# A change to a kernel

A Trainium2 kernel in raw Bass. Each change is traced through the code before it is run; then its result is given, and at the end why.

## The inputs

From the reference program:

~~~python
D_MODEL = 1024
BATCH = 1
SEQ = 256
DEPTH = 1
DEC_BATCH = 8
DEC_SEQ = 8
PAST_LEN = 2048
PAGE_SIZE = 128
HEAD_DIM = 64
MIX_WIDTH = D_MODEL
CONV_CH = MIX_WIDTH // 4
CONV_K = 31
NSA_HEADS = MIX_WIDTH // 2 // HEAD_DIM
NSA_KV_HEADS = max(1, NSA_HEADS // 4)
GQA_GROUP = NSA_HEADS // NSA_KV_HEADS
CMP_BLOCK = 64
SEL_BLOCK = 64
N_SEL = 16
WINDOW = 512
Q_BLOCK = 64
FORCE_SCORE = 1e4
RET_HEADS = MIX_WIDTH // 4 // HEAD_DIM
RET_CHUNK = 128
N_EXPERTS = 32
TOP_K = 4
D_FF = D_MODEL
SWIGLU_LIMIT = 7.0
SWIGLU_ALPHA = 1.702
MOE_BLOCK = 128
PLE_DIM = 256
DEEPNORM_ALPHA = (2 * DEPTH) ** 0.25
DEEPNORM_BETA = (8 * DEPTH) ** -0.25
LN_EPS = 1e-5
NEG_INF = -1e30
TINY = 1e-30
COL_CONV = 2 * CONV_CH
COL_Q = NSA_HEADS * HEAD_DIM
COL_KV = 6 * NSA_KV_HEADS * HEAD_DIM
COL_GATE = 3 * NSA_HEADS
COL_RET = 4 * RET_HEADS * HEAD_DIM
IN_COLS = COL_CONV + COL_Q + COL_KV + COL_GATE + COL_RET
kernel_name = 'hybrid_conv_nsa_retention_moe_decoder_step'
~~~

The reference program's inputs, by name, type and shape:

~~~text
x_prompt: float32 [1, 256, 1024]
x_sample: float32 [8, 8, 1024]
p_prompt: float32 [1, 1, 256, 256]
p_sample: float32 [1, 8, 8, 256]
cache_nsa_kv: float32 [1, 160, 128, 4, 2, 64]
cache_win_kv: float32 [1, 8, 512, 2, 2, 64]
state_ret: float32 [1, 8, 4, 64, 64]
state_conv: float32 [1, 8, 30, 256]
page_table: int32 [8, 16]
w_in: float32 [1, 1024, 2840]
w_out: float32 [1, 1024, 1024]
conv_w: float32 [1, 31, 256]
conv_b: float32 [1, 256]
conv_ln_g: float32 [1, 256]
conv_ln_b: float32 [1, 256]
ret_norm_g: float32 [1, 256]
ln1_g: float32 [1, 1024]
ln1_b: float32 [1, 1024]
w_router: float32 [1, 1024, 32]
b_router: float32 [1, 32]
w_up: float32 [1, 32, 1024, 2048]
b_up: float32 [1, 32, 2048]
w_down: float32 [1, 32, 1024, 1024]
b_down: float32 [1, 32, 1024]
w_ple: float32 [1, 256, 1024]
w_plg: float32 [1, 1024, 1024]
ln2_g: float32 [1, 1024]
ln2_b: float32 [1, 1024]
~~~

## The kernel

This version passes the check below. Parts that the changes do not touch are left out, as marked.

~~~python
import math
F = 4
D, NPR, NB, TS = 1024, 256, 8, 8
NSM = NB * TS
NT = NPR + NSM
KT = D // 128
HD, HEADS, KV, GQ = 64, 8, 2, 4
PAST, PAGE = 2048, 128
NPG = PAST // PAGE
WIN = 512
RH, CC, CK = 4, 256, 31
NE, TOPK, FF, PLE = 32, 4, 1024, 256
CAP = 64
ROUNDS = NT // CAP
ALPHA = 2 ** 0.25
EPS, TINY, NEG = 1e-5, 1e-30, -1e30
LIMIT, SALPHA = 7.0, 1.702
MT = [128, 128, 64]
TQ, TCK, TSK, TWK, TRQ, TRK, TA, TG, TCV, TSV, TWV, TGATE, TRV, TRG = 0, 4, 5, 6, 7, 9, 11, 13, 15, 16, 17, 18, 19, 21
NTILE = 23
def const_layout():
    sizes = dict(ident=128, lower=128, ones=128, headsum=128, iota64=64, iota32=32, kdec=RH, kdec_s=RH,
                 cdec=2, cdec_s=2, bmask=NB, tabwin=WIN, tabsel=WIN, chunkbase=4, tabnew=4 * 128,
                 tabcmp=32, pick=4 * 128, headmask=24, distp=384, distcmp=2 * 4)
    late = dict(dmask=RH * 128, dmask_s=RH * 64, qdec=2 * 128, qmask=2 * NB * 64)
    out, ends = {}, []
    for group in (sizes, late):
        at = 0
        for k, n in group.items():
            out[k] = (at, n)
            at += n
        ends.append(at)
    return out, ends[0], ends[1], set(late)
def constants():
# ... lines 35 to 37 left out
    def put(name, a):
        a = np.asarray(a, np.float64).reshape(a.shape[0], -1)
        o, w = lay[name]
        c = retention if name in late else early
        assert a.shape[1] == w, (name, a.shape, w)
        c[:a.shape[0], o:o + w] = a.astype(np.float32)
# ... lines 44 to 47 left out
    r = p
    b2, g, i, t = r // 64, r // 32 % 2, r // 8 % 4, r % 8
    put("headsum", ((b2[:, None] == b2) & (g[:, None] == g) & (t[:, None] == t)) * 1.0)
    put("iota64", np.tile(np.arange(64.0), (128, 1)))
    put("iota32", np.tile(np.arange(32.0), (128, 1)))
    lg = np.log1p(-np.exp2(-5.0 - np.arange(RH)))
    d = p[None, :] - p[:, None]
    put("dmask", np.stack([np.where(d >= 0, np.exp(lg[h] * np.maximum(d, 0)), 0) for h in range(RH)], 1))
    q = np.arange(64)
    ds = q[None, :] - q[:, None]
# ... lines 58 to 75 left out
    for k in range(4):
        ok = (q[None, :] // 8 == (2 * k + b2)[:, None]) & ((q % 8)[None, :] <= t[:, None])
        new.append(np.tile(np.where(ok, -slope[:, None] * (t[:, None] - (q % 8)[None, :]), NEG), (1, 2)))
# ... lines 79 to 116 left out
def build(nc, A, O):
# ... lines 118 to 121 left out
    ALU, ACT, AX = mybir.AluOpType, mybir.ActivationFunctionType, mybir.AxisListType.X
    MUL, ADD, SUB, MAXOP = ALU.mult, ALU.add, ALU.subtract, ALU.max
    JOB = jobs()
    LAY, NCONST, NLATE, LATE = const_layout()
    TE, VE, SE, GE = nc.tensor, nc.vector, nc.scalar, nc.gpsimd
    ctx = ExitStack()
    with ctx:
        def sem(name):
            return ctx.enter_context(nc.semaphore(name))
        def many(name, n):
            return [sem(f"{name}{k}") for k in range(n)]
        SIZE = 52960
        arena = ctx.enter_context(nc.sbuf_tensor("arena", [128, SIZE], f32))
        page_ids = ctx.enter_context(nc.sbuf_tensor("page_ids", [1, NB * NPG], i32))
        items_i = ctx.enter_context(nc.sbuf_tensor("items_i", [1, 1], i32))
        top_i = ctx.enter_context(nc.sbuf_tensor("top_i", [128, 3, 8], u32))
        conv_w = ctx.enter_context(nc.sbuf_tensor("conv_w", [128, 2, CK + 1], f32))
        psum = ctx.enter_context(nc.psum_tensor("psum", [128, 8, 512], f32))
        def split(a, dims):
            if len(dims) == 1:
                return a
            names = "abcd"[:len(dims)]
            return a.rearrange(f"p ({' '.join(names)}) -> p {' '.join(names)}",
                               **{x: d for x, d in zip(names, dims)})
        class Cut:
            def __init__(self, at, end):
                self.at, self.end = at, end
            def take(self, *dims):
                a = arena[:, self.at:self.at + math.prod(dims)]
                self.at += math.prod(dims)
                assert self.at <= self.end, (dims, self.at, self.end)
                return split(a, dims)
        SLOT = 2048
        U0 = 12 * SLOT
        C0 = U0 + NTILE * NT
# ... lines 157 to 167 left out
        uT = Cut(U0, C0).take(NTILE, NT)
        early_sb = arena[:, C0:C0 + NCONST]
        def const(name, *dims):
            o, n = LAY[name]
            return split((late_sb if name in LATE else early_sb)[:, o:o + n], dims or (n,))
        ident, ones = const("ident"), const("ones")
        rc = Cut(R0, M0)
        kvR = rc.take(3, 6, 128)
        gateR = rc.take(3, 24)
        rvR, rgR, rkR = rc.take(3, 256), rc.take(3, 256), rc.take(3, 256)
# ... lines 178 to 183 left out
        PT = xc.take(22, 128)
# ... lines 185 to 196 left out
        gsig, gs, gtmp = sm.take(3, 24), sm.take(4, 3), split(PT[:, 0, 0:96], (4, 24))
# ... lines 198 to 203 left out
        S, Qbd, Vnew = su.take(2688), su.take(NB, 64), su.take(128)
# ... lines 205 to 207 left out
        retR, convR, sig = ru.take(3, 256), ru.take(3, 256), ru.take(3, 256)
# ... lines 209 to 213 left out
        ec = Cut(X0, SIZE)
        wr, br, pT = ec.take(KT, NE), ec.take(NE), ec.take(2, NT)
        bup = ec.take(NE, 16)
        NI = ROUNDS * NE
        rank_all, gate_all = ec.take(3, NI + 8), ec.take(3, NI + 8)
        Mk, G = ec.take(3, NE), ec.take(3, NE)
        lg, etmp, top8, idxf, g4 = ec.take(NE), ec.take(NE), ec.take(8), ec.take(8), ec.take(8)
        r1 = ec.take(8)
        stats2, mv2, rstd2 = ec.take(2, 6), ec.take(2), ec.take(1)
        P, PG, PGT = ec.take(3, CAP), ec.take(3, 128), ec.take(384)
        xg, hu, y = ec.take(KT, CAP), ec.take(2 * FF), ec.take(D)
        gg, uu, ee, act_sb = ec.take(8, CAP), ec.take(8, CAP), ec.take(8, CAP), ec.take(8, CAP)
        bdn = hu[:, 0:D]
        sg = hu[:, D:2 * D]
        GTs = y[:, 0:NT]
        assert ec.at <= SIZE
        bank_full, bank_free = many("bank_full", 8), many("bank_free", 8)
# ... lines 231 to 233 left out
        sin_in, xrow_in, ln1_in, ln2_in, moe_in = sem("sin_in"), sem("xrow_in"), sem("ln1_in"), sem("ln2_in"), sem("moe_in")
        vnew_in = sem("vnew_in")
        conv_e, conv_ready = sem("conv_e"), sem("conv_ready")
        gate_e, gsig_ready, qbd_ready = sem("gate_e"), sem("gsig_ready"), sem("qbd_ready")
        means_ready, cmp_max, cmp_exp, pcm_ready = sem("means_ready"), sem("cmp_max"), sem("cmp_exp"), sem("pcm_ready")
        pgc_ready = sem("pgc_ready")
        s_max, s_exp, s_fac, s_scaled = sem("s_max"), sem("s_exp"), sem("s_fac"), sem("s_scaled")
# ... lines 241 to 243 left out
        ret_e, ret_done, convn_in, conv_sig, mix_ready = sem("ret_e"), sem("ret_done"), sem("convn_in"), sem("conv_sig"), sem("mix_ready")
# ... lines 245 to 248 left out
        P_ready, PG_ready, gathered, xg_ready = sem("P_ready"), sem("PG_ready"), sem("gathered"), sem("xg_ready")
        up_done, hu_ready, PG_turned, PGT_ready = sem("up_done"), sem("hu_ready"), sem("PG_turned"), sem("PGT_ready")
        hu_turned, g_ready, e_ready, act_ready = sem("hu_turned"), sem("g_ready"), sem("e_ready"), sem("act_ready")
# ... lines 252 to 255 left out
        def bank(job):
            return JOB[job] % 8
        def ps(job):
            return psum[:, bank(job), :]
        def full(eng, job):
            eng.wait_ge(bank_full[bank(job)], JOB[job] // 8 + 1)
        def freed(eng, job):
            eng.wait_ge(bank_free[bank(job)], JOB[job] // 8 + 1)
        def open_bank(pe, job):
            if JOB[job] >= 8:
                pe.wait_ge(bank_free[bank(job)], JOB[job] // 8)
        def steps(eng, s, start=0):
            n = [0]
            def seen(ins):
                n[0] += 1
                ins.then_inc(s, 1)
                eng.wait_ge(s, start + n[0])
            seen.count = n
            return seen
        CONV_STEPS = 2 * 2 * (1 + 2 * (CK - 1))
        NSLOPE = [-(2.0 ** -(hh + 1)) for hh in range(HEADS)]
# ... lines 277 to 281 left out
            def tile_load(j):
                if j >= 4:
                    full(sp, ("proj", j - 4))
                sp.dma_start(w_in[:, j % 4], A["w_in"][j]).then_inc(w_in_here[j % 4], 16)
            def batch_load(b):
                if b >= 3:
                    full(sp, ("o", (b - 3) // 2))
                with sp.Fori(0, NPG) as k:
                    page = sp.value_load(page_ids[0:1, bass.ds(k + b * NPG, 1)], min_val=0, max_val=A["pages"].shape[0] - 1)
                    dst = wslot[:, (b % 3) * 4:(b % 3) * 4 + 4, :].rearrange("p a b -> p (a b)")
                    sp.dma_start(dst[:, bass.ds(k * 512, 512)],
                                 A["pages"][bass.ds(page, 1), :, :].rearrange("a p n -> (a p) n")).then_inc(kv_here[b % 3], 16)
                sp.dma_start(win[:, b % 3], A["windows"][b]).then_inc(kv_here[b % 3], 16)
# ... lines 295 to 326 left out
            def weights(e, c):
                if c < 8:
                    src = up[e, c] if isinstance(e, int) else up[bass.ds(e, 1), c].rearrange("e p n -> (e p) n")
                    return sp.dma_start(wslot[:, c], src).then_inc(w_here[c], 16)
                dst = wslot[:, c].rearrange("p (a n) -> p a n", a=2)
                src = down[e, c - 8] if isinstance(e, int) else down[bass.ds(e, 1), c - 8].rearrange("e p a n -> (e p) a n")
                return sp.dma_start(dst, src).then_inc(w_here[c], 16)
# ... lines 334 to 343 left out
            def item_loads(i, e):
                for c in range(12):
                    if c == 7:
                        sp.wait_ge(up_done, i * 4)
                    else:
                        sp.wait_ge(w_used[c], i)
                    weights(e, c)
# ... lines 351 to 359 left out
        def _(pe):
            def mm(out, lhsT, rhs, start, stop):
                return TE.matmul(out, lhsT, rhs, start=start, stop=stop, skip_group_check=True)
            def turn(out, in_):
                return TE.transpose(out, in_, ident[0:in_.shape[0], 0:in_.shape[0]])
            def close(ins, job):
                ins.then_inc(bank_full[bank(job)], 1)
            def tok(m):
                return slice(m * 128, m * 128 + MT[m])
# ... lines 369 to 379 left out
            for m in range(3):
                for what, tiles in (("rowsA", (TCK, TCV, TSK, TSV)), ("rowsB", (TWK, TWV, TGATE)),
# ... lines 382 to 384 left out
                    for n, t in enumerate(tiles):
                        K = 24 if t == TGATE else 128
                        last = turn(ps(job)[0:MT[m], n * 128:n * 128 + K], uT[0:K, t, tok(m)])
                    close(last, job)
            open_bank(pe, ("gates",))
            pe.wait_ge(gsig_ready, 2)
            for p in range(4):
                last = mm(ps(("gates",))[:, 24 * p:24 * p + 24], const("pick", 4, 128)[0:64, p], gsig[0:64, 2], True, True)
            close(last, ("gates",))
            pe.wait_ge(qbd_ready, 1)
            for p in range(4):
                slot = [(2 * p + b2) % 3 for b2 in range(2)]
# ... lines 397 to 411 left out
                close(mm(ps(job)[:, 0:32], const("headsum"), pcm, True, True), job)
# ... lines 413 to 459 left out
            def prompt_scores(qi, hh):
                i, g = hh % 4, hh // 4
                gp = slice(g * 64, g * 64 + 64)
                Kq = 128 * (qi + 1)
                job = ("ps", qi, hh)
                open_bank(pe, job)
                q = uT[gp, TQ + i, qi * 128:qi * 128 + 128]
                mm(ps(job)[:, 0:Kq], q, uT[gp, TSK, 0:Kq], True, True)
                close(mm(ps(job)[:, 256:256 + Kq], q, uT[gp, TWK, 0:Kq], True, True), job)
# ... lines 469 to 516 left out
            def head(hh):
                return slice((hh % 2) * 64, (hh % 2) * 64 + 64)
            for c in range(3):
                M = MT[c]
# ... lines 521 to 648 left out
            def gather(i1):
                pe.wait_ge(P_ready, i1)
                for k in range(KT):
                    for m in range(3):
                        last = mm(psum[:, 6, k * CAP:(k + 1) * CAP], h[0:MT[m], m, k * 128:k * 128 + 128],
                                  P[0:MT[m], m], m == 0, m == 2)
                last.then_inc(gathered, 1)
            def scatter(i):
                pe.wait_ge(y_ready, i + 1)
                pe.wait_ge(PGT_ready, i + 1)
                for n in range(6):
                    m, c = n // 2, n % 2
                    if n >= 2:
                        pe.wait_ge(added, i * 6 + (n - 1))
                    mm(psum[:, 6 + c, :], PGT[0:CAP, m * 128:m * 128 + 128], y[0:CAP, c * 512:c * 512 + 512], True, True)\
                        .then_inc(scattered, 1)
# ... lines 665 to 668 left out
            with pe.Fori(0, ROUNDS) as r:
                with pe.If(n_items > r * NE):
                    with pe.Fori(0, NE) as e:
# ... lines 672 to 685 left out
                            last = turn(psum[:, 7, tok(m)], PG[0:MT[m], m])
                        last.then_inc(PG_turned, 1)
                        pe.wait_ge(hu_ready, i * 4 + 4)
                        gather(i + 2)
                        for s in range(2):
                            for j in range(8):
                                cols = hu[0:CAP, 2 * j * 128 + s:2 * (j + 1) * 128:2]
                                last = turn(psum[:, 4 + s, j * CAP:(j + 1) * CAP], cols)
                        last.then_inc(hu_turned, 1)
                        pe.wait_ge(act_ready, i + 1)
                        for j in range(8):
                            if j % 2 == 0:
                                pe.wait_ge(w_here[8 + j // 2], i * 16 + 16)
                            for c in range(2):
                                at = (j % 2) * D + c * 512
# ... lines 701 to 705 left out
        def _(act):
            seen = steps(act, act_step)
            def root(n, v):
                act.wait_ge(var_ready, n + 1)
                SE.activation(v, v, ACT.Sqrt).then_inc(std_ready, 1)
            def take(job, *pairs):
                full(act, job)
                for dst, src in pairs:
                    last = SE.activation(dst, src, ACT.Copy)
                last.then_inc(bank_free[bank(job)], 1)
# ... lines 716 to 719 left out
            for j in range(0, NTILE, 2):
                full(act, ("proj", j))
                scale = 0.125 if j in (TQ, TQ + 1, TQ + 2, TQ + 3, TRK, TRK + 1) else 1.0
                SE.activation(uT[:, j], ps(("proj", j))[:, 0:NT], ACT.Copy, scale=scale).then_inc(bank_free[bank(("proj", j))], 1)
            freed(act, ("proj", TG))
            freed(act, ("proj", TG + 1))
            SE.activation(uT[:, TG:TG + 2], uT[:, TG:TG + 2], ACT.Exp, scale=-1.0).then_inc(conv_e, 1)
            for m in range(3):
                M = MT[m]
                b = ps(("rowsB", m))
                take(("rowsB", m), (kvR[0:M, m, 4:6], b[0:M, 0:256].rearrange("p (a b) -> p a b", a=2)),
                     (gateR[0:M, m], b[0:M, 256:280]))
                freed(act, ("rowsB", m))
                SE.activation(gsig[0:M, m], gateR[0:M, m], ACT.Exp, scale=-1.0).then_inc(gate_e, 1)
                take(("rowsD", m), (rkR[0:M, m], ps(("rowsD", m))[0:M, 0:256]))
            freed(act, ("rowsA", 2))
            full(act, ("rowsD", 2))
# ... lines 737 to 758 left out
                def soften(n):
                    for b2 in range(2):
                        act.wait_ge(p_max, 2 * n + b2 + 1)
                        Kq = 128 * (n // 8 + 1)
                        SE.activation(Sp[:, n % 4, b2, 0:Kq], Sp[:, n % 4, b2, 0:Kq], ACT.Exp, bias=nmxp[:, n % 4, b2:b2 + 1],
                                      accum_out=sump[:, n % 4, b2:b2 + 1]).then_inc(p_exp, 1)
                def scale_p(n):
                    act.wait_ge(p_fac, n + 1)
                    Kq = 128 * (n // 8 + 1)
                    seen(SE.activation(Sp[:, n % 4, 0, 0:Kq], Sp[:, n % 4, 0, 0:Kq], ACT.Copy, scale=facp[:, n % 4, 0:1]))
                    SE.activation(Sp[:, n % 4, 1, 0:Kq], Sp[:, n % 4, 1, 0:Kq], ACT.Copy, scale=facp[:, n % 4, 1:2]).then_inc(p_scaled, 1)
# ... lines 770 to 781 left out
                        soften(qi * 8 + 2 * i + 3)
            full(act, ("po", 1, 3))
            freed(act, ("rowsC", 2))
            SE.activation(sig[:, 0:2], rgR[:, 0:2], ACT.Exp, scale=-1.0).then_inc(ret_e, 1)
            SE.activation(sig[0:64, 2], rgR[0:64, 2], ACT.Exp, scale=-1.0).then_inc(ret_e, 1)
            for m in range(3):
                root(m, rstd[0:MT[m]])
            for m in range(3):
                root(3 + m, rstd[0:MT[m], 0:1])
            for m in range(3):
                act.wait_ge(convn_in, m + 1)
                M = MT[m]
                SE.activation(sig[0:M, m], convR[0:M, m], ACT.Exp, scale=-1.0).then_inc(conv_sig, 1)
            for m in range(3):
                root(6 + m, rstd2[0:MT[m]])
            for m in range(3):
                M = MT[m]
                act.wait_ge(top_ready, m + 1)
                SE.activation(g4[0:M, 0:4], top8[0:M, 0:4], ACT.Exp, bias=r1[0:M, 0:1], accum_out=r1[0:M, 1:2]).then_inc(top_exp, 1)
            for m in range(3):
                M = MT[m]
                for c in range(2):
                    job = ("plg", m, c)
                    full(act, job)
                    if m or c:
                        freed(act, ("ple", m, 0) if c else ("ple", m - 1, 1))
                    SE.activation(sg[0:M, 0:512], ps(job)[0:M], ACT.Exp, scale=-1.0).then_inc(bank_free[bank(job)], 1)
            def gathered_copy(i1):
                act.wait_ge(gathered, i1)
                SE.activation(xg, psum[:, 6, :].rearrange("p (k n) -> p k n", k=KT), ACT.Copy).then_inc(xg_ready, 1)
            gathered_copy(1)
            act.wait_ge(items_ready, 1)
            n_items = act.value_load(items_i[0:1, 0:1], min_val=NE, max_val=NI)
            with act.Fori(0, ROUNDS) as r:
                with act.If(n_items > r * NE):
                    with act.Fori(0, NE) as e:
                        i = r * NE + e
                        for n in range(4):
                            act.wait_ge(up_done, i * 4 + (n + 1))
                            SE.activation(hu[0:CAP, n * 512:n * 512 + 512], psum[0:CAP, n, :], ACT.Copy).then_inc(hu_ready, 1)
                        act.wait_ge(PG_turned, i + 1)
                        SE.activation(PGT[0:CAP, 0:NT], psum[0:CAP, 7, 0:NT], ACT.Copy).then_inc(PGT_ready, 1)
                        act.wait_ge(g_ready, i + 1)
                        SE.activation(ee, gg, ACT.Exp, scale=-SALPHA).then_inc(e_ready, 1)
                        gathered_copy(i + 2)
                        act.wait_ge(w_used[11], i + 1)
                        SE.activation(y[0:CAP].rearrange("p (c n) -> p c n", c=2), psum[0:CAP, 4:6, :], ACT.Copy).then_inc(y_ready, 1)
            for m in range(3):
                root(9 + m, rstd2[0:MT[m]])
        @block.vector
        def _(dve):
            seen = steps(dve, dve_step)
            def take(job, *pairs):
                full(dve, job)
                for dst, src in pairs:
                    last = VE.tensor_copy(dst, src)
                last.then_inc(bank_free[bank(job)], 1)
                freed(dve, job)
            def sigmoid_of(e):
                seen(VE.tensor_scalar(e, e, 1.0, None, ADD))
                seen(VE.reciprocal(e, e))
            roots = [0]
            def inverse_root(seen, out, var):
                roots[0] += 1
                VE.tensor_scalar(out, var, EPS, None, ADD).then_inc(var_ready, 1)
                dve.wait_ge(std_ready, roots[0])
                seen(VE.reciprocal(out, out))
            def normed(seen, src, dst, n, width, mvt, stt, rs):
                for k in range(n):
                    w = width // n
                    seen(VE.bn_stats(stt[:, k], src[:, k * w:(k + 1) * w]))
                seen(VE.bn_aggr(mvt, stt[:, 0:n]))
                inverse_root(seen, rs, mvt[:, 1:2])
                seen(VE.tensor_scalar(dst, src, mvt[:, 0:1], rs, SUB, MUL))
# ... lines 856 to 858 left out
            for j in range(1, NTILE, 2):
                full(dve, ("proj", j))
                scale = 0.125 if j in (TQ, TQ + 1, TQ + 2, TQ + 3, TRK, TRK + 1) else 1.0
                VE.tensor_scalar(uT[:, j], ps(("proj", j))[:, 0:NT], scale, None, MUL).then_inc(bank_free[bank(("proj", j))], 1)
            seen(VE.memset(score[:, 0:1], 1e4))
            seen(VE.memset(score[:, 31:33], 1e4))
            dve.wait_ge(conv_e, 1)
            sigmoid_of(uT[:, TG:TG + 2])
            freed(dve, ("proj", TA))
            freed(dve, ("proj", TA + 1))
            dve.wait_ge(conv_in, 48)
# ... lines 870 to 874 left out
            for m in range(3):
                M = MT[m]
                a, c = ps(("rowsA", m)), ps(("rowsC", m))
                take(("rowsA", m), (kvR[0:M, m, 0:4], a[0:M].rearrange("p (a b) -> p a b", a=4)))
                take(("rowsC", m), (rvR[0:M, m], c[0:M, 0:256]), (rgR[0:M, m], c[0:M, 256:512]))
            dve.wait_ge(gate_e, 3)
            seen(VE.tensor_scalar(gsig[:, 0:2], gsig[:, 0:2], 1.0, None, ADD))
            seen(VE.tensor_scalar(gsig[0:64, 2], gsig[0:64, 2], 1.0, None, ADD))
            VE.reciprocal(gsig[:, 0:2], gsig[:, 0:2]).then_inc(gsig_ready, 1)
            VE.reciprocal(gsig[0:64, 2], gsig[0:64, 2]).then_inc(gsig_ready, 1)
            for kind, t in enumerate((TCK, TCV)):
                seen(VE.tensor_reduce(cmp_p[:, kind], uT[:, t, 0:NPR].rearrange("p (n s) -> p n s", s=64), AX, ADD))
            VE.tensor_scalar(cmp_p, cmp_p, 1.0 / 64, None, MUL).then_inc(pmean_ready, 1)
# ... lines 888 to 993 left out
            def prompt_factor(n):
                qi, hh = n // 8, (n % 8) // 2 + 4 * (n % 2)
                dve.wait_ge(p_exp, 2 * n + 2)
                f = facp[:, n % 4]
                seen(VE.tensor_scalar(f, sump[:, n % 4], TINY, None, MAXOP))
                seen(VE.reciprocal(f, f))
                VE.tensor_tensor(f, f, gsig[:, qi, 3 * hh + 1:3 * hh + 3], MUL).then_inc(p_fac, 1)
# ... lines 1001 to 1039 left out
            def heads(a):
                return a.rearrange("p (h e) -> p h e", h=RH)
            def weigh(c, decay):
                M = MT[c]
                for z in range(2):
                    job = ("att", c, z)
                    full(dve, job)
                    VE.tensor_tensor(attT[0:M, z::2, 0:M], ps(job)[0:M].rearrange("p (h e) -> p h e", h=RH)[:, z::2, 0:M],
                                     decay[0:M, z::2], MUL).then_inc(bank_free[bank(job)], 1)
            def take_ro(c):
                M = MT[c]
                for z in range(2):
                    job = ("ro", c, z)
                    take(job, (heads(retR[0:M, c])[:, z::2], heads(ps(job)[0:M, 0:256])[:, z::2]))
# ... lines 1054 to 1056 left out
                VE.tensor_tensor(heads(kd), heads(rkR[:, c]), const("kdec").unsqueeze(2).to_broadcast([128, RH, 64]), MUL)\
# ... lines 1058 to 1072 left out
            VE.tensor_tensor(heads(kd[0:64]), heads(rkR[0:64, 2]), const("kdec_s")[0:64].unsqueeze(2).to_broadcast([64, RH, 64]), MUL)
# ... lines 1074 to 1089 left out
            for hp in range(2):
                job = ("rS_s", hp)
                full(dve, job)
                VE.scalar_tensor_tensor(out=s_in[:, hp], in0=s_in[:, hp], scalar=const("cdec_s")[:, hp:hp + 1],
                                        in1=ps(job).rearrange("p (b e) -> p b e", b=NB), op0=MUL, op1=ADD)\
                    .then_inc(bank_free[bank(job)], 1)
            dve.wait_ge(vec_in, 16)
            dve.wait_ge(ret_e, 2)
            for m in range(3):
                M = MT[m]
                sigmoid_of(sig[0:M, m])
                seen(VE.tensor_tensor(sig[0:M, m], sig[0:M, m], rgR[0:M, m], MUL))
                for hh in range(RH):
                    seen(VE.bn_stats(stats[0:M, hh], retR[0:M, m, hh * 64:hh * 64 + 64]))
# ... lines 1104 to 1116 left out
            for m in range(3):
                M = MT[m]
                take(("cv", m), (convR[0:M, m], ps(("cv", m))[0:M, 0:256]))
                normed(seen, convR[0:M, m], convR[0:M, m], 1, CC, mv[0:M, 0], stats[0:M], rstd[0:M, 0:1])
                seen(VE.tensor_tensor(convR[0:M, m], convR[0:M, m], vecs[0:M, 0], MUL))
                VE.tensor_tensor(convR[0:M, m], convR[0:M, m], vecs[0:M, 1], ADD).then_inc(convn_in, 1)
            for m in range(3):
                M = MT[m]
                dve.wait_ge(conv_sig, m + 1)
                sigmoid_of(sig[0:M, m])
                VE.tensor_tensor(convR[0:M, m], convR[0:M, m], sig[0:M, m], MUL).then_inc(mix_ready, 1)
            for m in range(3):
                M, job = MT[m], ("mx", m)
# ... lines 1130 to 1135 left out
            for m in range(3):
                M = MT[m]
# ... lines 1138 to 1148 left out
            for m in range(3):
                for c in range(2):
                    job = ("hT", m, c)
                    M = MT[m]
                    take(job, (hT[:, 4 * c:4 * c + 4, m * 128:m * 128 + M], ps(job).rearrange("p (k n) -> p k n", k=4)[:, :, 0:M]))
            dve.wait_ge(moe_in, 16 * 5)
            for m in range(3):
# ... lines 1156 to 1161 left out
                seen(VE.tensor_copy(idxf[0:M], top_i[0:M, m, :]))
                VE.tensor_scalar(r1[0:M, 0:1], top8[0:M, 0:1], -1.0, None, MUL).then_inc(top_ready, 1)
                seen(VE.memset(Mk[0:M, m], 0.0))
                seen(VE.memset(G[0:M, m], 0.0))
                for k in range(TOPK):
                    last = VE.scalar_tensor_tensor(out=Mk[0:M, m], in0=const("iota32")[0:M], scalar=idxf[0:M, k:k + 1], in1=Mk[0:M, m],
                                                   op0=ALU.is_equal, op1=ADD)
                    if k < TOPK - 1:
                        seen(last)
                last.then_inc(mask_ready, 1)
                dve.wait_ge(top_exp, m + 1)
                seen(VE.reciprocal(r1[0:M, 2:3], r1[0:M, 1:2]))
                seen(VE.tensor_scalar(g4[0:M, 0:4], g4[0:M, 0:4], r1[0:M, 2:3], None, MUL))
                for k in range(TOPK):
                    seen(VE.tensor_scalar(etmp[0:M], const("iota32")[0:M], idxf[0:M, k:k + 1], g4[0:M, k:k + 1], ALU.is_equal, MUL))
                    seen(VE.tensor_tensor(G[0:M, m], G[0:M, m], etmp[0:M], ADD))
            for m in range(3):
                M = MT[m]
                for c in range(2):
                    cols = slice(c * 512, c * 512 + 512)
                    freed(dve, ("plg", m, c))
                    s = sg[0:M, 0:512]
                    sigmoid_of(s)
                    job = ("ple", m, c)
                    full(dve, job)
                    VE.tensor_tensor(acc[0:M, m, cols], s, ps(job)[0:M], MUL).then_inc(bank_free[bank(job)], 1)
                    freed(dve, job)
                    seen(VE.scalar_tensor_tensor(out=acc[0:M, m, cols], in0=h[0:M, m, cols], scalar=ALPHA,
# ... lines 1190 to 1203 left out
            full(dve, job)
            VE.tensor_reduce(r1[:, 3:4], ps(job)[:, 0:NE], AX, MAXOP).then_inc(bank_free[bank(job)], 1)
            freed(dve, job)
            seen(VE.tensor_scalar(lg[:, 0:ROUNDS], const("iota64")[:, 0:ROUNDS], float(CAP), r1[:, 3:4], MUL, ALU.is_lt))
            seen(VE.tensor_reduce(r1[:, 4:5], lg[:, 0:ROUNDS], AX, ADD))
            seen(VE.tensor_scalar(r1[:, 4:5], r1[:, 4:5], float(NE), None, MUL))
            VE.tensor_copy(items_i[0:1, 0:1], r1[0:1, 4:5]).then_inc(items_ready, 1)
            take(("GT",), (GTs[0:NE], ps(("GT",))[0:NE, 0:NT]))
            for m in range(3):
                M = MT[m]
# ... lines 1214 to 1219 left out
            def choose(seen, out, i, gated):
                for m in range(3):
                    M = MT[m]
                    if gated:
                        last = VE.tensor_scalar(out[0:M, m, 0:CAP], const("iota64")[0:M], rank_all[0:M, m, bass.ds(i, 1)],
                                                gate_all[0:M, m, bass.ds(i, 1)], ALU.is_equal, MUL)
                    else:
                        last = VE.tensor_scalar(out[0:M, m], const("iota64")[0:M], rank_all[0:M, m, bass.ds(i, 1)],
                                                None, ALU.is_equal)
                return last
            seen(VE.memset(PG[:, :, CAP:], 0.0))
            choose(seen, P, 0, False).then_inc(P_ready, 1)
            VE.memset(y[0:CAP], 0.0).then_inc(y_ready, 1)
            VE.memset(PGT[0:CAP], 0.0).then_inc(PGT_ready, 1)
            dve.wait_ge(items_ready, 1)
            n_items = dve.value_load(items_i[0:1, 0:1], min_val=NE, max_val=NI)
            LINKS = 4
            def add_item(i, n):
                m, c = n // 2, n % 2
                dve.wait_ge(scattered, i * 6 + (n + 1))
                a = acc[0:MT[m], m, c * 512:c * 512 + 512]
                VE.tensor_tensor(a, a, psum[0:MT[m], 6 + c, :], ADD).then_inc(added, 1)
            with dve.Fori(0, ROUNDS) as r:
                with dve.If(n_items > r * NE):
                    with dve.Fori(0, NE) as e:
                        i = r * NE + e
                        lseen = steps(dve, dve_loop, i * LINKS)
                        dve.wait_ge(gathered, i + 1)
                        choose(lseen, PG, i, True).then_inc(PG_ready, 1)
                        choose(lseen, P, i + 1, False).then_inc(P_ready, 1)
                        for n in range(6):
                            add_item(i, n)
                        dve.wait_ge(hu_turned, i + 1)
                        b = bup[:, bass.ds(e, 1)].rearrange("p a (s j) -> p (a s) j", s=2)
                        gp_, up_ = (psum[:, 4 + s, :].rearrange("p (j n) -> p j n", j=8) for s in range(2))
                        lseen(VE.tensor_tensor(gg, gp_, b[:, 0].unsqueeze(2).to_broadcast([128, 8, CAP]), ADD))
                        VE.tensor_scalar(gg, gg, LIMIT, None, ALU.min).then_inc(g_ready, 1)
                        lseen(VE.tensor_tensor(uu, up_, b[:, 1].unsqueeze(2).to_broadcast([128, 8, CAP]), ADD))
                        VE.tensor_scalar(uu, uu, LIMIT, -LIMIT, ALU.min, MAXOP)
                        dve.wait_ge(e_ready, i + 1)
                        lseen(VE.tensor_scalar(ee, ee, 1.0, None, ADD))
                        VE.reciprocal(ee, ee)
                        lseen(VE.scalar_tensor_tensor(out=uu, in0=uu, scalar=1.0, in1=gg, op0=ADD, op1=MUL))
                        VE.tensor_tensor(act_sb, uu, ee, MUL).then_inc(act_ready, 1)
                        assert lseen.count[0] == LINKS
            dve.wait_ge(added, n_items * 6)
            for n in range(6):
# ... lines 1267 to 1269 left out
            for m in range(3):
                M = MT[m]
# ... lines 1272 to 1332 left out
    cols = [q[:, :, i].reshape(D, 128) for i in range(4)] + [kv[:, 0], kv[:, 2], kv[:, 4]]
    cols += [at["rq"], at["rk"], at["a"], at["g"], kv[:, 1], kv[:, 3], kv[:, 5], at["gate"], np.zeros((D, 104), w.dtype), at["rv"], at["rg"]]
    cols = np.concatenate(cols, 1)
# ... lines 1336 to 1346 left out
    def ktiles(m):
        return m.reshape(-1, 128, m.shape[1]).transpose(1, 0, 2)
    def spread(v):
        return np.broadcast_to(v, (128,) + v.shape)
# ... lines 1351 to 1365 left out
OUTPUTS = dict(y=(NT, D), nsa_p=(NPR, 4, 128), nsa_s=(NSM, 4, 128), win_p=(NPR, 2, 128), win_s=(NB, WIN, 256),
               ret_p=(128, 2, 64), ret_s=(128, 2, NB, 64), conv_p=(128, 2, CK - 1), conv_s=(128, 2, NB, CK - 1))
def kernel(**inputs):
# ... lines 1369 to 1374 left out
    A = {k: nc.dram_tensor(f"in_{k}", v.shape, mybir.dt.from_np(v.dtype), kind="ExternalInput").ap() for k, v in arrays.items()}
    O = {k: nc.dram_tensor(f"out_{k}", s, mybir.dt.float32, kind="ExternalOutput").ap() for k, s in OUTPUTS.items()}
# ... lines 1377 to 1388 left out
~~~

## The check

Each version is built for the chip and then run in the instruction-level simulator with its race detector on. The run must end, and the outputs must be finite and agree with the reference within bounds. A version can fail by a data race, a semaphore race, a deadlock, NaN or inf, wrong values, a read of memory that it has not written, or a refusal by the build. The simulator fills memory that was never written with NaN and refuses most reads of bytes that still belong to an earlier tile.

## Change 1, to the kernel above

~~~diff
--- before.py
+++ after.py
@@ -10,8 +10,8 @@
 WIN = 512
 RH, CC, CK = 4, 256, 31
 NE, TOPK, FF, PLE = 32, 4, 1024, 256
-CAP = 64
-ROUNDS = NT // CAP
+CAP = 128
+ROUNDS = -(-NT // CAP)
 ALPHA = 2 ** 0.25
 EPS, TINY, NEG = 1e-5, 1e-30, -1e30
 LIMIT, SALPHA = 7.0, 1.702
@@ -19,7 +19,7 @@
 TQ, TCK, TSK, TWK, TRQ, TRK, TA, TG, TCV, TSV, TWV, TGATE, TRV, TRG = 0, 4, 5, 6, 7, 9, 11, 13, 15, 16, 17, 18, 19, 21
 NTILE = 23
 def const_layout():
-    sizes = dict(ident=128, lower=128, ones=128, headsum=128, iota64=64, iota32=32, kdec=RH, kdec_s=RH,
+    sizes = dict(ident=128, lower=128, ones=128, headsum=128, iota=128, kdec=RH, kdec_s=RH,
                  cdec=2, cdec_s=2, bmask=NB, tabwin=WIN, tabsel=WIN, chunkbase=4, tabnew=4 * 128,
                  tabcmp=32, pick=4 * 128, headmask=24, distp=384, distcmp=2 * 4)
     late = dict(dmask=RH * 128, dmask_s=RH * 64, qdec=2 * 128, qmask=2 * NB * 64)
@@ -48,8 +48,7 @@
     r = p
     b2, g, i, t = r // 64, r // 32 % 2, r // 8 % 4, r % 8
     put("headsum", ((b2[:, None] == b2) & (g[:, None] == g) & (t[:, None] == t)) * 1.0)
-    put("iota64", np.tile(np.arange(64.0), (128, 1)))
-    put("iota32", np.tile(np.arange(32.0), (128, 1)))
+    put("iota", np.tile(np.arange(128.0), (128, 1)))
     lg = np.log1p(-np.exp2(-5.0 - np.arange(RH)))
     d = p[None, :] - p[:, None]
     put("dmask", np.stack([np.where(d >= 0, np.exp(lg[h] * np.maximum(d, 0)), 0) for h in range(RH)], 1))
@@ -220,9 +219,10 @@
         lg, etmp, top8, idxf, g4 = ec.take(NE), ec.take(NE), ec.take(8), ec.take(8), ec.take(8)
         r1 = ec.take(8)
         stats2, mv2, rstd2 = ec.take(2, 6), ec.take(2), ec.take(1)
-        P, PG, PGT = ec.take(3, CAP), ec.take(3, 128), ec.take(384)
+        P, PG, PGT = ec.take(3, CAP), ec.take(3, CAP), ec.take(384)
         xg, hu, y = ec.take(KT, CAP), ec.take(2 * FF), ec.take(D)
-        gg, uu, ee, act_sb = ec.take(8, CAP), ec.take(8, CAP), ec.take(8, CAP), ec.take(8, CAP)
+        gg, uu = ec.take(8, CAP), ec.take(8, CAP)
+        act_sb = Cut(U0 + 6 * D, C0).take(8, CAP)
         bdn = hu[:, 0:D]
         sg = hu[:, D:2 * D]
         GTs = y[:, 0:NT]
@@ -234,7 +234,7 @@
         sin_in, xrow_in, ln1_in, ln2_in, moe_in = sem("sin_in"), sem("xrow_in"), sem("ln1_in"), sem("ln2_in"), sem("moe_in")
         vnew_in = sem("vnew_in")
         conv_e, conv_ready = sem("conv_e"), sem("conv_ready")
-        gate_e, gsig_ready, qbd_ready = sem("gate_e"), sem("gsig_ready"), sem("qbd_ready")
+        gsig_ready, qbd_ready = sem("gsig_ready"), sem("qbd_ready")
         means_ready, cmp_max, cmp_exp, pcm_ready = sem("means_ready"), sem("cmp_max"), sem("cmp_exp"), sem("pcm_ready")
         pgc_ready = sem("pgc_ready")
         s_max, s_exp, s_fac, s_scaled = sem("s_max"), sem("s_exp"), sem("s_fac"), sem("s_scaled")
@@ -387,7 +387,7 @@
                         last = turn(ps(job)[0:MT[m], n * 128:n * 128 + K], uT[0:K, t, tok(m)])
                     close(last, job)
             open_bank(pe, ("gates",))
-            pe.wait_ge(gsig_ready, 2)
+            pe.wait_ge(gsig_ready, 3)
             for p in range(4):
                 last = mm(ps(("gates",))[:, 24 * p:24 * p + 24], const("pick", 4, 128)[0:64, p], gsig[0:64, 2], True, True)
             close(last, ("gates",))
@@ -649,8 +649,10 @@
             def gather(i1):
                 pe.wait_ge(P_ready, i1)
                 for k in range(KT):
+                    if k == 4:
+                        pe.wait_ge(PGT_ready, i1)
                     for m in range(3):
-                        last = mm(psum[:, 6, k * CAP:(k + 1) * CAP], h[0:MT[m], m, k * 128:k * 128 + 128],
+                        last = mm(psum[:, 6 + k // 4, (k % 4) * CAP:(k % 4 + 1) * CAP], h[0:MT[m], m, k * 128:k * 128 + 128],
                                   P[0:MT[m], m], m == 0, m == 2)
                 last.then_inc(gathered, 1)
             def scatter(i):
@@ -686,14 +688,16 @@
                             last = turn(psum[:, 7, tok(m)], PG[0:MT[m], m])
                         last.then_inc(PG_turned, 1)
                         pe.wait_ge(hu_ready, i * 4 + 4)
+                        for half_ in range(2):
+                            for s in range(2):
+                                for j in range(4 * half_, 4 * half_ + 4):
+                                    cols = hu[:, 2 * j * 128 + s:2 * (j + 1) * 128:2]
+                                    last = turn(psum[:, 2 * half_ + s, (j % 4) * CAP:(j % 4 + 1) * CAP], cols)
+                            last.then_inc(hu_turned, 1)
                         gather(i + 2)
-                        for s in range(2):
-                            for j in range(8):
-                                cols = hu[0:CAP, 2 * j * 128 + s:2 * (j + 1) * 128:2]
-                                last = turn(psum[:, 4 + s, j * CAP:(j + 1) * CAP], cols)
-                        last.then_inc(hu_turned, 1)
-                        pe.wait_ge(act_ready, i + 1)
                         for j in range(8):
+                            if j % 4 == 0:
+                                pe.wait_ge(act_ready, i * 2 + (j // 4 + 1))
                             if j % 2 == 0:
                                 pe.wait_ge(w_here[8 + j // 2], i * 16 + 16)
                             for c in range(2):
@@ -723,14 +727,14 @@
                 SE.activation(uT[:, j], ps(("proj", j))[:, 0:NT], ACT.Copy, scale=scale).then_inc(bank_free[bank(("proj", j))], 1)
             freed(act, ("proj", TG))
             freed(act, ("proj", TG + 1))
-            SE.activation(uT[:, TG:TG + 2], uT[:, TG:TG + 2], ACT.Exp, scale=-1.0).then_inc(conv_e, 1)
+            SE.activation(uT[:, TG:TG + 2], uT[:, TG:TG + 2], ACT.Sigmoid).then_inc(conv_e, 1)
             for m in range(3):
                 M = MT[m]
                 b = ps(("rowsB", m))
                 take(("rowsB", m), (kvR[0:M, m, 4:6], b[0:M, 0:256].rearrange("p (a b) -> p a b", a=2)),
                      (gateR[0:M, m], b[0:M, 256:280]))
                 freed(act, ("rowsB", m))
-                SE.activation(gsig[0:M, m], gateR[0:M, m], ACT.Exp, scale=-1.0).then_inc(gate_e, 1)
+                SE.activation(gsig[0:M, m], gateR[0:M, m], ACT.Sigmoid).then_inc(gsig_ready, 1)
                 take(("rowsD", m), (rkR[0:M, m], ps(("rowsD", m))[0:M, 0:256]))
             freed(act, ("rowsA", 2))
             full(act, ("rowsD", 2))
@@ -782,8 +786,8 @@
                         soften(qi * 8 + 2 * i + 3)
             full(act, ("po", 1, 3))
             freed(act, ("rowsC", 2))
-            SE.activation(sig[:, 0:2], rgR[:, 0:2], ACT.Exp, scale=-1.0).then_inc(ret_e, 1)
-            SE.activation(sig[0:64, 2], rgR[0:64, 2], ACT.Exp, scale=-1.0).then_inc(ret_e, 1)
+            SE.activation(sig[:, 0:2], rgR[:, 0:2], ACT.Sigmoid).then_inc(ret_e, 1)
+            SE.activation(sig[0:64, 2], rgR[0:64, 2], ACT.Sigmoid).then_inc(ret_e, 1)
             for m in range(3):
                 root(m, rstd[0:MT[m]])
             for m in range(3):
@@ -791,7 +795,7 @@
             for m in range(3):
                 act.wait_ge(convn_in, m + 1)
                 M = MT[m]
-                SE.activation(sig[0:M, m], convR[0:M, m], ACT.Exp, scale=-1.0).then_inc(conv_sig, 1)
+                SE.activation(sig[0:M, m], convR[0:M, m], ACT.Sigmoid).then_inc(conv_sig, 1)
             for m in range(3):
                 root(6 + m, rstd2[0:MT[m]])
             for m in range(3):
@@ -805,10 +809,10 @@
                     full(act, job)
                     if m or c:
                         freed(act, ("ple", m, 0) if c else ("ple", m - 1, 1))
-                    SE.activation(sg[0:M, 0:512], ps(job)[0:M], ACT.Exp, scale=-1.0).then_inc(bank_free[bank(job)], 1)
+                    SE.activation(sg[0:M, 0:512], ps(job)[0:M], ACT.Sigmoid).then_inc(bank_free[bank(job)], 1)
             def gathered_copy(i1):
                 act.wait_ge(gathered, i1)
-                SE.activation(xg, psum[:, 6, :].rearrange("p (k n) -> p k n", k=KT), ACT.Copy).then_inc(xg_ready, 1)
+                SE.activation(xg.rearrange("p (a k) n -> p a (k n)", a=2), psum[:, 6:8, :], ACT.Copy).then_inc(xg_ready, 1)
             gathered_copy(1)
             act.wait_ge(items_ready, 1)
             n_items = act.value_load(items_i[0:1, 0:1], min_val=NE, max_val=NI)
@@ -821,8 +825,10 @@
                             SE.activation(hu[0:CAP, n * 512:n * 512 + 512], psum[0:CAP, n, :], ACT.Copy).then_inc(hu_ready, 1)
                         act.wait_ge(PG_turned, i + 1)
                         SE.activation(PGT[0:CAP, 0:NT], psum[0:CAP, 7, 0:NT], ACT.Copy).then_inc(PGT_ready, 1)
-                        act.wait_ge(g_ready, i + 1)
-                        SE.activation(ee, gg, ACT.Exp, scale=-SALPHA).then_inc(e_ready, 1)
+                        for half_ in range(2):
+                            act.wait_ge(g_ready, i * 2 + (half_ + 1))
+                            js = slice(4 * half_, 4 * half_ + 4)
+                            SE.activation(act_sb[:, js], gg[:, js], ACT.Sigmoid, scale=SALPHA).then_inc(e_ready, 1)
                         gathered_copy(i + 2)
                         act.wait_ge(w_used[11], i + 1)
                         SE.activation(y[0:CAP].rearrange("p (c n) -> p c n", c=2), psum[0:CAP, 4:6, :], ACT.Copy).then_inc(y_ready, 1)
@@ -837,9 +843,6 @@
                     last = VE.tensor_copy(dst, src)
                 last.then_inc(bank_free[bank(job)], 1)
                 freed(dve, job)
-            def sigmoid_of(e):
-                seen(VE.tensor_scalar(e, e, 1.0, None, ADD))
-                seen(VE.reciprocal(e, e))
             roots = [0]
             def inverse_root(seen, out, var):
                 roots[0] += 1
@@ -863,7 +866,6 @@
             seen(VE.memset(score[:, 0:1], 1e4))
             seen(VE.memset(score[:, 31:33], 1e4))
             dve.wait_ge(conv_e, 1)
-            sigmoid_of(uT[:, TG:TG + 2])
             freed(dve, ("proj", TA))
             freed(dve, ("proj", TA + 1))
             dve.wait_ge(conv_in, 48)
@@ -877,11 +879,6 @@
                 a, c = ps(("rowsA", m)), ps(("rowsC", m))
                 take(("rowsA", m), (kvR[0:M, m, 0:4], a[0:M].rearrange("p (a b) -> p a b", a=4)))
                 take(("rowsC", m), (rvR[0:M, m], c[0:M, 0:256]), (rgR[0:M, m], c[0:M, 256:512]))
-            dve.wait_ge(gate_e, 3)
-            seen(VE.tensor_scalar(gsig[:, 0:2], gsig[:, 0:2], 1.0, None, ADD))
-            seen(VE.tensor_scalar(gsig[0:64, 2], gsig[0:64, 2], 1.0, None, ADD))
-            VE.reciprocal(gsig[:, 0:2], gsig[:, 0:2]).then_inc(gsig_ready, 1)
-            VE.reciprocal(gsig[0:64, 2], gsig[0:64, 2]).then_inc(gsig_ready, 1)
             for kind, t in enumerate((TCK, TCV)):
                 seen(VE.tensor_reduce(cmp_p[:, kind], uT[:, t, 0:NPR].rearrange("p (n s) -> p n s", s=64), AX, ADD))
             VE.tensor_scalar(cmp_p, cmp_p, 1.0 / 64, None, MUL).then_inc(pmean_ready, 1)
@@ -1097,7 +1094,6 @@
             dve.wait_ge(ret_e, 2)
             for m in range(3):
                 M = MT[m]
-                sigmoid_of(sig[0:M, m])
                 seen(VE.tensor_tensor(sig[0:M, m], sig[0:M, m], rgR[0:M, m], MUL))
                 for hh in range(RH):
                     seen(VE.bn_stats(stats[0:M, hh], retR[0:M, m, hh * 64:hh * 64 + 64]))
@@ -1123,7 +1119,6 @@
             for m in range(3):
                 M = MT[m]
                 dve.wait_ge(conv_sig, m + 1)
-                sigmoid_of(sig[0:M, m])
                 VE.tensor_tensor(convR[0:M, m], convR[0:M, m], sig[0:M, m], MUL).then_inc(mix_ready, 1)
             for m in range(3):
                 M, job = MT[m], ("mx", m)
@@ -1164,7 +1159,7 @@
                 seen(VE.memset(Mk[0:M, m], 0.0))
                 seen(VE.memset(G[0:M, m], 0.0))
                 for k in range(TOPK):
-                    last = VE.scalar_tensor_tensor(out=Mk[0:M, m], in0=const("iota32")[0:M], scalar=idxf[0:M, k:k + 1], in1=Mk[0:M, m],
+                    last = VE.scalar_tensor_tensor(out=Mk[0:M, m], in0=const("iota")[0:M, 0:NE], scalar=idxf[0:M, k:k + 1], in1=Mk[0:M, m],
                                                    op0=ALU.is_equal, op1=ADD)
                     if k < TOPK - 1:
                         seen(last)
@@ -1173,7 +1168,7 @@
                 seen(VE.reciprocal(r1[0:M, 2:3], r1[0:M, 1:2]))
                 seen(VE.tensor_scalar(g4[0:M, 0:4], g4[0:M, 0:4], r1[0:M, 2:3], None, MUL))
                 for k in range(TOPK):
-                    seen(VE.tensor_scalar(etmp[0:M], const("iota32")[0:M], idxf[0:M, k:k + 1], g4[0:M, k:k + 1], ALU.is_equal, MUL))
+                    seen(VE.tensor_scalar(etmp[0:M], const("iota")[0:M, 0:NE], idxf[0:M, k:k + 1], g4[0:M, k:k + 1], ALU.is_equal, MUL))
                     seen(VE.tensor_tensor(G[0:M, m], G[0:M, m], etmp[0:M], ADD))
             for m in range(3):
                 M = MT[m]
@@ -1181,7 +1176,6 @@
                     cols = slice(c * 512, c * 512 + 512)
                     freed(dve, ("plg", m, c))
                     s = sg[0:M, 0:512]
-                    sigmoid_of(s)
                     job = ("ple", m, c)
                     full(dve, job)
                     VE.tensor_tensor(acc[0:M, m, cols], s, ps(job)[0:M], MUL).then_inc(bank_free[bank(job)], 1)
@@ -1204,7 +1198,7 @@
             full(dve, job)
             VE.tensor_reduce(r1[:, 3:4], ps(job)[:, 0:NE], AX, MAXOP).then_inc(bank_free[bank(job)], 1)
             freed(dve, job)
-            seen(VE.tensor_scalar(lg[:, 0:ROUNDS], const("iota64")[:, 0:ROUNDS], float(CAP), r1[:, 3:4], MUL, ALU.is_lt))
+            seen(VE.tensor_scalar(lg[:, 0:ROUNDS], const("iota")[:, 0:ROUNDS], float(CAP), r1[:, 3:4], MUL, ALU.is_lt))
             seen(VE.tensor_reduce(r1[:, 4:5], lg[:, 0:ROUNDS], AX, ADD))
             seen(VE.tensor_scalar(r1[:, 4:5], r1[:, 4:5], float(NE), None, MUL))
             VE.tensor_copy(items_i[0:1, 0:1], r1[0:1, 4:5]).then_inc(items_ready, 1)
@@ -1221,19 +1215,18 @@
                 for m in range(3):
                     M = MT[m]
                     if gated:
-                        last = VE.tensor_scalar(out[0:M, m, 0:CAP], const("iota64")[0:M], rank_all[0:M, m, bass.ds(i, 1)],
+                        last = VE.tensor_scalar(out[0:M, m, 0:CAP], const("iota")[0:M], rank_all[0:M, m, bass.ds(i, 1)],
                                                 gate_all[0:M, m, bass.ds(i, 1)], ALU.is_equal, MUL)
                     else:
-                        last = VE.tensor_scalar(out[0:M, m], const("iota64")[0:M], rank_all[0:M, m, bass.ds(i, 1)],
+                        last = VE.tensor_scalar(out[0:M, m], const("iota")[0:M], rank_all[0:M, m, bass.ds(i, 1)],
                                                 None, ALU.is_equal)
                 return last
-            seen(VE.memset(PG[:, :, CAP:], 0.0))
             choose(seen, P, 0, False).then_inc(P_ready, 1)
             VE.memset(y[0:CAP], 0.0).then_inc(y_ready, 1)
             VE.memset(PGT[0:CAP], 0.0).then_inc(PGT_ready, 1)
             dve.wait_ge(items_ready, 1)
             n_items = dve.value_load(items_i[0:1, 0:1], min_val=NE, max_val=NI)
-            LINKS = 4
+            LINKS = 8
             def add_item(i, n):
                 m, c = n // 2, n % 2
                 dve.wait_ge(scattered, i * 6 + (n + 1))
@@ -1249,18 +1242,19 @@
                         choose(lseen, P, i + 1, False).then_inc(P_ready, 1)
                         for n in range(6):
                             add_item(i, n)
-                        dve.wait_ge(hu_turned, i + 1)
-                        b = bup[:, bass.ds(e, 1)].rearrange("p a (s j) -> p (a s) j", s=2)
-                        gp_, up_ = (psum[:, 4 + s, :].rearrange("p (j n) -> p j n", j=8) for s in range(2))
-                        lseen(VE.tensor_tensor(gg, gp_, b[:, 0].unsqueeze(2).to_broadcast([128, 8, CAP]), ADD))
-                        VE.tensor_scalar(gg, gg, LIMIT, None, ALU.min).then_inc(g_ready, 1)
-                        lseen(VE.tensor_tensor(uu, up_, b[:, 1].unsqueeze(2).to_broadcast([128, 8, CAP]), ADD))
-                        VE.tensor_scalar(uu, uu, LIMIT, -LIMIT, ALU.min, MAXOP)
-                        dve.wait_ge(e_ready, i + 1)
-                        lseen(VE.tensor_scalar(ee, ee, 1.0, None, ADD))
-                        VE.reciprocal(ee, ee)
-                        lseen(VE.scalar_tensor_tensor(out=uu, in0=uu, scalar=1.0, in1=gg, op0=ADD, op1=MUL))
-                        VE.tensor_tensor(act_sb, uu, ee, MUL).then_inc(act_ready, 1)
+                        bias = bup[:, bass.ds(e, 1)].rearrange("p a (s j) -> p (a s) j", s=2)
+                        for half_ in range(2):
+                            js = slice(4 * half_, 4 * half_ + 4)
+                            g_t, u_t = (psum[:, 2 * half_ + s, :].rearrange("p (j n) -> p j n", j=4) for s in range(2))
+                            gate, up_, sg_ = gg[:, js], uu[:, js], act_sb[:, js]
+                            dve.wait_ge(hu_turned, i * 2 + (half_ + 1))
+                            lseen(VE.tensor_tensor(gate, g_t, bias[:, 0, js].unsqueeze(2).to_broadcast([128, 4, CAP]), ADD))
+                            VE.tensor_scalar(gate, gate, LIMIT, None, ALU.min).then_inc(g_ready, 1)
+                            lseen(VE.tensor_tensor(up_, u_t, bias[:, 1, js].unsqueeze(2).to_broadcast([128, 4, CAP]), ADD))
+                            lseen(VE.tensor_scalar(up_, up_, LIMIT, -LIMIT, ALU.min, MAXOP))
+                            lseen(VE.scalar_tensor_tensor(out=up_, in0=up_, scalar=1.0, in1=gate, op0=ADD, op1=MUL))
+                            dve.wait_ge(e_ready, i * 2 + (half_ + 1))
+                            VE.tensor_tensor(sg_, up_, sg_, MUL).then_inc(act_ready, 1)
                         assert lseen.count[0] == LINKS
             dve.wait_ge(added, n_items * 6)
             for n in range(6):
~~~

### Trace

1. The hunks in order.
   - `CAP` 64→128, `ROUNDS` 5→3, so `NI` 160→96.
   - `iota64` and `iota32` become `iota`, 128 wide.
   - `PG` becomes `(3, CAP)`. `ee` goes. `act_sb` moves to `U0 + 6 * D`.
   - `gate_e` goes. The PE waits for `gsig_ready` 3.
   - `gather` writes banks 6 and 7, with a `PGT_ready` wait at k=4.
   - `hu` is transposed into banks 0..3 in two halves, before `gather(i + 2)`. `act_ready` is waited on per half.
   - ACT uses Sigmoid for `uT`, `gsig`, `sig`, `sg` and `act_sb`. `gathered_copy` reads two banks.
   - DVE loses `sigmoid_of`, the `gsig` block and the `PG` memset. `LINKS` becomes 8, and the expert arithmetic is halved.

2. Constants. The early group grows by 128 − 96 = 32 floats per partition. `put("iota", ...)` supplies [128, 128]. The router uses read `[0:M, 0:NE]`, 32 wide, against `Mk` and `etmp` of 32. `choose` reads 128 against `P` and `PG` of 128. The round test compares 0, 128, 256 with the largest count, which covers 320 tokens.

3. Space. In `ec`, `P` adds 192 and `xg` adds 512. The two rank tables lose 2·3·64 = 384. `gg, uu` take 2048, which the old four took together. The net growth is 320 floats, plus the 32 of constants. `ec` itself sums to 9663 floats, but the line that sets `X0` is left out, so the total cannot be formed. `act_sb` spans `U0`+6144 to `U0`+7168, and `C0` is `U0`+23·320 = `U0`+7360, so its assertion holds.

4. Is the new place of `act_sb` shared with live data? `uT` lies there, but its readers belong to the projection and attention phases, long before the first g_ready. The names placed on `U0` later are not printed, so nothing is concluded about them.

5. `gsig`. ACT increments `gsig_ready` after each of three Sigmoids, so the value 3 means all are complete, before `pick` reads `gsig[0:64, 2]`. DVE lost its wait on `gate_e` 3. `prompt_factor` reads `gsig` after `p_exp`, a later ACT increment, and the Trainium skill's PSUM page states that ScalarE's queue is strict FIFO. The removed wait stood before `cmp_p`, which reads `uT[:, 4]`, written by ACT. `dve.wait_ge(conv_e, 1)` remains, and its Sigmoid follows all even `proj` copies. That closes the removed wait.

6. The other sigmoids.
   - `sig` after `ret_e` 2 is multiplied by `rgR`, which DVE took and waited for.
   - For `convR`, the removed `seen` calls once separated the ADD from the multiply. Now `conv_sig` m+1 comes from ACT, which waited for `convn_in` m+1, that is, for that ADD.
   - `sg` is read after `freed(dve, ("plg", m, c))`. The next ACT write waits for the previous `ple` bank to be freed, an increment on the DVE multiply that reads `sg`.
   - Sigmoid needs no added one and no reciprocal, and Exp with scale −1 followed by those two gave the same function.

7. First gather. `gather(1)` fills bank 6 with k=0..3 at columns 0, 128, 256, 384, then bank 7 with k=4..7. Could bank 7 still hold an unread job? The wait `PGT_ready` 1 is met by DVE's memset of `PGT`, after DVE's takes of its own jobs. DVE had also waited for `plg` to be freed, which are ACT's last printed bank reads. The memset waits for nothing from this gather, so no cycle forms. Each column group finishes m=0..2 before the next `start`, so the bank-wide clearing of the bits harms no open sum.

8. `gathered_copy`. `xg` viewed as [128, 2, 512] matches `psum[:, 6:8, :]`. A later scatter into 6 and 7 waits for `y_ready`, incremented by ACT after that copy. For item 0 it is the DVE memset that gives `y_ready` 1, but bank 6 is written first by scatter n=0 and already needed ordering against the copy. Bank 7 follows it on the PE. The line that waits for `xg_ready` lies in 672 to 685, left out.

9. Loop, item 0. The PG transposes fill bank 7 columns 0..319 on 128 partitions, and ACT copies them, making `PGT_ready` 2. `gather(2)` waits for `PGT_ready` 2 at k=4, exactly that copy. For item 10 it waits for 12, and the memset plus copies 0..10 give 12. For item 95 it waits for 97, likewise met. `choose(P, 96)` reads column 96 of tables 104 wide. The last two `added` counts before bank 7 is reused depend on left-out lines, a need that the PG transpose into bank 7 already had.

10. The transposes of `hu` into banks 0..3. The PE waits for `hu_ready` 4i+4, so ACT has read all four banks. The columns for j=7, s=1 are 1793..2047 step 2, 128 of them. Half 0 uses banks 0 and 1, half 1 banks 2 and 3, each bank with four blocks of 128. `hu_turned` reaches 1, 2; 21, 22 at i=10; 191, 192 at i=95, and DVE waits for the same values. Can the next item's up matmuls overwrite banks DVE still reads? The PE waits for `act_ready` 2i+2 at j=4, after both halves' reads. `hu` is rewritten only after the next item's `up_done`, which follows the transposes in PE order.

11. DVE arithmetic. Each half has four `lseen` calls: gate add, up add, clamp, product. Two halves make 8, equal to `LINKS`, and `choose` calls none. The gate clamp has no own wait, but two later DVE operations are waited for before the product reads it. ACT reads the gate after `g_ready` and writes `act_sb`; DVE multiplies in place after `e_ready`. Each `tensor_tensor` has one PSUM input at most. The formula gives (up+1)·gate·sigmoid(1.702·gate).

12. `act_sb` reuse. ACT writes it for item i+1 after having waited for `w_used[11]` i+1 before its `y` copy, so the down matmuls of item i are finished. Down output in banks 4 and 5 has no DVE reader now. The old `y` copy is ordered by `y_ready` in `scatter(i)`.

13. Is there a cycle? The PE needs `hu_ready`, `P_ready` and `PGT_ready`, all given before ACT asks for `g_ready` and before DVE asks for `hu_turned`. DVE's halves need ACT's Sigmoid, which needs only `g_ready`. ACT's wait for `gathered` comes after both halves, and that gather does not need them. `scatter` reads `PGT` columns up to 383; 320..383 are zeroed on all 128 partitions. No cycle and no unwritten read appear.

14. Weighing. No printed line leads to a fault. The riskiest new access is the gather into bank 7, closed by `pe.wait_ge(PGT_ready, i1)`. What remains is the unprinted layout: the arena total, and any neighbour of `act_sb`. The forecast is that the version passes.

Verdict before the run: it passes the check (chance of passing: 82 in 100).

### Result

The version passed the check.

## Why change 1 passed

A near version failed with a data race:

~~~text
PsumBankConflict: PSUM bank conflict (core 0): PE WRITE(psum) and the earlier Activation READ(psum) both use PSUM bank 7, partitions 0-31, and nothing orders them: the earlier instruction is Activation instruction #167 and engine PE is only synchronized with Activation instructions through #166.
Prior Instruction I-2745 : ACT Activation wait:S[PG_turned]>=R[Activation_tmp_2742] out=[dt.float32@arena_set+45471:[[52960, 128], [1, 320]]] in=[dt.float32@psum_set+3584:[[4096, 128], [1, 320]], 0, 1, 0] func=ActivationFunctionType.Copy  update:S[PGT_ready]++1
[cut]
~~~

From that version to this one:

~~~diff
--- before.py
+++ after.py
@@ -650,4 +650,6 @@
                 pe.wait_ge(P_ready, i1)
                 for k in range(KT):
+                    if k == 4:
+                        pe.wait_ge(PGT_ready, i1)
                     for m in range(3):
                         last = mm(psum[:, 6 + k // 4, (k % 4) * CAP:(k % 4 + 1) * CAP], h[0:MT[m], m, k * 128:k * 128 + 128],
~~~

The place most likely to break was the second half of `gather`. With `CAP = 128` the gathered tokens need two banks, so k = 4 to 7 write bank 7. In the kernel before the change, `gather` wrote bank 6 only. In each item ACT also reads bank 7: `SE.activation(PGT[0:CAP, 0:NT], psum[0:CAP, 7, 0:NT], ACT.Copy).then_inc(PGT_ready, 1)`.

Before `gather(i + 2)` the PE waits for `hu_ready`, whose increments stand on ACT's four earlier copies. That says nothing of the `PGT` copy after them. The line that orders it is `pe.wait_ge(PGT_ready, i1)` at `k == 4`: item 0 calls `gather(2)`, and value 2 is the `PGT` memset plus ACT's first copy.

The near version lacks just these two lines. Its message names a PE write against the earlier ACT read of bank 7, and the printed I-2745 is that copy, with `update:S[PGT_ready]++1`. The PE was synchronized only through Activation #166, one short of #167.

The rule comes from the message and from the Trainium skill's PSUM page: accesses by two engines to one bank and quadrant must be ordered, whatever the columns. By that page an overlap on the chip raises `PSUM_COLLISION` and can give wrong data. Neither version was run on a chip.

The trace in hindsight. The forecast was right. Step 9 decided it: the memset and copies 0 to i give `PGT_ready` i+2, the value `gather(i + 2)` needs before bank 7; at item 95 that is 97. Recounted: 9663 floats in `ec`, net growth 320, columns 1793 to 2047, `hu_turned` 191 and 192, eight links.

Steps 3, 4, 8, 9 and 12 rested partly on left-out lines: the start of `ec`, the neighbours of `act_sb`, the wait on `xg_ready`, the wait for the last adds out of bank 7, and the increment of `w_used[11]`. The pass settles these for the build and the simulator: the arena fits, and no race or wrong value followed from them. It settles nothing about the chip.

To carry over. When a matmul output grows into a further PSUM bank, list every other engine's accesses to that bank in the quadrants written, before the loop and in it, earlier trips included, and check that the PE waits, directly or through an engine that has waited, on the increment attached to each such access or to a later compute instruction or drain of that engine, not on an earlier increment from the same engine.
